# A change to a kernel

A Trainium2 kernel in Tile for eight cores. Each change is traced through the code before it is run; then its result is given, and at the end why.

## The inputs

From the reference program:

~~~python
D_MODEL = 1024
BATCH = 1
SEQ = 256
DEPTH = 1
DEC_BATCH = 1
DEC_SEQ = 1024
PAST_LEN = 128
H_RET = 4
DK_RET = 128
DV_RET = 128
RET_CHUNK = 128
H_HG = 4
DK_HG = 128
DV_HG = 128
HG_CHUNK = 64
N_EXPERTS = 16
CAPACITY_FACTOR = 2
D_EXPERT = 2048
ROPE_BASE = 10000.0
NORM_EPS = 1e-6
RET_QK = H_RET * DK_RET
RET_V = H_RET * DV_RET
HG_K = H_HG * DK_HG
HG_V = H_HG * DV_HG
COL_SIZES = [RET_QK, RET_QK, RET_V, RET_V, HG_K, HG_V, HG_K, HG_K, HG_V, D_MODEL, D_MODEL]
D_IN = int(sum(COL_SIZES))
kernel_name = "hybrid_bidir_retention_hgrn2_ec_moe"
_drawn_inputs = setup_float32
def setup_float32(seed: int = 0) -> dict:
    key = jax.random.key(0)
    ks = jax.random.split(key, 24)
    nrm = lambda k, shape, scale: jax.random.normal(k, shape, jnp.float32) * scale
    gain = lambda k, shape: 1.0 + 0.01 * jax.random.normal(k, shape, jnp.float32)
    L, D = DEPTH, D_MODEL
    return {
        "x_prompt": nrm(ks[0], (BATCH, SEQ, D), 1.0),
        "x_sample": nrm(ks[1], (DEC_BATCH, DEC_SEQ, D), 1.0),
        "c_prompt": nrm(ks[2], (BATCH, D), 1.0),
        "c_sample": nrm(ks[3], (DEC_BATCH, D), 1.0),
        "w_ada": nrm(ks[4], (L, D, 6 * D), 0.5 * D ** -0.5),
        "b_ada": nrm(ks[5], (L, 6 * D), 0.01),
        "g_pre1": gain(ks[6], (L, D)),
        "g_post1": gain(ks[7], (L, D)),
        "w_in": nrm(ks[8], (L, D, D_IN), D ** -0.5),
        "gn_ret": gain(ks[9], (L, RET_V)),
        "gn_hg": gain(ks[10], (L, HG_V)),
        "lb_logits": nrm(ks[11], (L + 1, HG_K), 0.5),
        "w_br_ret": nrm(ks[12], (L, RET_V, D), RET_V ** -0.5),
        "w_br_hg": nrm(ks[13], (L, HG_V, D), HG_V ** -0.5),
        "w_out": nrm(ks[14], (L, D, D), D ** -0.5),
        "g_pre2": gain(ks[15], (L, D)),
        "g_post2": gain(ks[16], (L, D)),
        "w_router": nrm(ks[17], (L, D, N_EXPERTS), D ** -0.5),
        "w_gate": nrm(ks[18], (L, N_EXPERTS, D, D_EXPERT), D ** -0.5),
        "w_up": nrm(ks[19], (L, N_EXPERTS, D, D_EXPERT), D ** -0.5),
        "w_down": nrm(ks[20], (L, N_EXPERTS, D_EXPERT, D), D_EXPERT ** -0.5),
    }
def setup_float32(seed=0):
    import zlib
    import numpy as np
    out = dict(_drawn_inputs(seed))
    spreads = {}
    factors = {'g_pre1': 2.843,
     'g_post1': 3.163,
     'gn_ret': 6.272,
     'gn_hg': 5.029,
     'g_pre2': 2.682,
     'g_post2': 8.0}
    for name, (base, spread) in spreads.items():
        noise = np.random.default_rng([zlib.crc32(name.encode()), seed]).standard_normal(out[name].shape)
        drawn = base * np.exp(spread * noise) if base else spread * noise
        out[name] = __import__('jax').numpy.asarray(drawn.astype(out[name].dtype))
    for name, factor in factors.items():
        out[name] = (out[name] * factor).astype(out[name].dtype)
    return out
def setup_inputs():
    return {k: jnp.asarray(v).astype(jnp.bfloat16) for k, v in setup_float32(0).items()}
~~~

## The kernel

This version passes the check below. Parts that the changes do not touch are left out, as marked.

~~~python
import numpy as np
from concourse import mybir, bass, tile
from concourse.kernels.custom_comms.mesh import tile_mesh_reducescatter_device
from concourse.kernels.custom_comms.operand import DstId, remote_transfer
from concourse.libnrt import (
    TRN2_NUM_CORES_PER_NODE,
    PhysicalAddress,
    get_dma_mask_from_physical,
    logical_to_physical_core_id,
)
F32 = mybir.dt.float32
BF = mybir.dt.bfloat16
F16 = mybir.dt.float16
I32 = mybir.dt.int32
I16 = mybir.dt.int16
A = mybir.AluOpType
AF = mybir.ActivationFunctionType
G8 = [list(range(8))]
EPS = 1e-6
NT = 1680
def input_shard_spec():
    e8 = (None, ("core_a", "core_b", "hbm"), None, None)
    return {
        "x_prompt": (None, "hbm", None),
        "x_sample": (None, "hbm", None),
        "w_gate": e8,
        "w_up": e8,
        "w_down": e8,
    }
def _tables():
    tab = np.zeros((8, 128, NT), np.float32)
    inv = 1.0 / (np.float32(10000.0) ** (np.arange(64, dtype=np.float32) / np.float32(64)))
    for pid in range(8):
# ... lines 34 to 37 left out
        T = tab[pid]
# ... lines 39 to 49 left out
        for n in range(4):
            T[:, 1665 + n] = np.exp(lg * 128 * (n if t else 3 - n))
        T[:, 1672] = np.exp(lg * (127 - i)) * sc
        T[:, 1673] = np.exp(lg * i) * sc
        T[:, 1674] = np.exp(lg * 128)
        T[:, 1675] = 1.0 if t else -1.0
        T[:, 1676] = -T[:, 1675]
    p = np.arange(128)
# ... lines 58 to 67 left out
    for g in range(8):
        R = 2 * (g % 4) + g // 4
# ... lines 70 to 85 left out
def kernel(tc, ins, outs):
# ... lines 87 to 95 left out
    V, S, PE, PO, SP = nc.vector, nc.scalar, nc.tensor, nc.gpsimd, nc.sync
    es = ExitStack()
    def ag(dst, src, pat):
        with tc.collective(replica_groups=G8, shared_outs=[dst], sems=1) as cc:
            inc = cc.remote_dma_broadcast_einops(dst, src, remote_sem=cc.sems[0], repeat=pat)
            cc.wait_inc(cc.sems[0], inc, acquire=[dst])
    def pair(dst, src):
        with tc.collective(replica_groups=G8, shared_outs=[dst], sems=2) as cc:
            passed = cc.remote_sem_update_broadcast(cc.sems[1]).ins
            for arm in tc.SwitchCoreId([mybir.EngineType.Pool], n=4 * TRN2_NUM_CORES_PER_NODE):
                _p2p(cc, arm, arm.logical ^ 1, [(src, dst, 8)])
            cc.wait_inc(cc.sems[0], 8, acquire=[dst])
            cc.wait_inc(cc.sems[1], passed.remote_sem_inc(), acquire=[dst])
    with es:
        per = es.enter_context(tc.tile_pool(name="per", bufs=1))
        ps = es.enter_context(tc.tile_pool(name="ps", bufs=1, space=bass.MemoryType.PSUM))
        w1s, mes, zes = ExitStack(), ExitStack(), ExitStack()
        w1 = w1s.enter_context(tc.tile_pool(name="w1", bufs=1, side="right"))
        wzp = zes.enter_context(tc.tile_pool(name="wzp", bufs=1, side="right"))
        fr = mes.enter_context(tc.tile_pool(name="fr", bufs=1))
        def pst(tag, bufs, shape=(128, 512), dt=F32):
            return ps.tile(list(shape), dt, name=tag, tag=tag, bufs=bufs)
        def psS(shape=(128, 512), dt=F32):
            return pst("s", 3, shape, dt)
        def psP(shape=(128, 512), dt=F32):
            return pst("p", 2, shape, dt)
        def mt(nme, shape=(128, 640), dt=F32, tag=None, bufs=1):
            return fr.tile(list(shape), dt, name=nme, tag=tag or nme, bufs=bufs)
# ... lines 124 to 128 left out
        S.dma_start(out=vr[96:97, :], in_=ins["gn_ret"][:, bass.ds(h * 128, 128)])
        SP.dma_start(out=vr[97:98, :], in_=ins["gn_hg"][:, bass.ds(h * 128, 128)])
        S.dma_start(out=vr[98:100, :], in_=ins["lb_logits"][:, bass.ds(h * 128, 128)])
        cst = per.tile([128, 514], F32, name="cst")
        PO.dma_start(out=cst[:], in_=cstd[:, :])
        IDF, ONF = cst[:, 0:128], cst[:, 128:256]
# ... lines 135 to 138 left out
        S.dma_start(out=wa[:, :, 0:256], in_=adv[:, :, bass.ds(pid * 256, 256)])
# ... lines 140 to 147 left out
        def lw(*nms):
            for nme in nms:
                SP.dma_start(out=wh[:, :, slot[nme], :], in_=wiv[:, :, bass.ds(h * 128 + gcol[nme], 128)])
        lw("ff")
        wz = wzp.tile([128, 8, 2048], BF, name="wz")
        wbr = w1.tile([128, 2, 4, 1024], BF, name="wbr")
        wo = w1.tile([128, 8, 1024], BF, name="wo")
        wr = per.tile([128, 8, 16], BF, name="wr")
        IDB = per.tile([128, 128], BF, name="IDB")
        V.tensor_copy(out=IDB[:], in_=IDF)
        IDH = per.tile([128, 128], F16, name="IDH")
        V.tensor_copy(out=IDH[:], in_=IDF)
        ONB = per.tile([128, 128], BF, name="ONB")
        V.tensor_copy(out=ONB[:], in_=ONF)
        ONS = per.tile([128, 128], BF, name="ONS")
        V.tensor_scalar(out=ONS[:], in0=ONF, scalar1=1.0 / 1024, scalar2=None, op0=A.mult)
        eps = per.tile([128, 1], F32, name="eps")
        V.memset(eps[:], EPS)
        pv = psP((128, 100), BF)
        PE.transpose(pv[:], vr[:], IDB[0:100, 0:100])
        vc = per.tile([128, 100], F32, name="vc")
# ... lines 169 to 171 left out
        S.activation(out=cs[:], in_=vc[:, 0:16], func=AF.Tanh, scale=0.5)
# ... lines 173 to 178 left out
        lb = per.tile([128, 4], F32, name="lb")
        V.tensor_tensor(out=lb[:, 3:4], in0=vc[:, 98:99], in1=vc[:, 99:100], op=A.subtract)
        S.activation(out=lb[:, 0:1], in_=lb[:, 3:4], func=AF.Tanh, scale=0.5)
# ... lines 182 to 184 left out
        FSC, NFSC, FBI = lb[:, 1:2], lb[:, 2:3], lb[:, 3:4]
        gq = per.tile([128, 2], F32, name="gq")
        V.tensor_scalar(out=gq[:], in0=vc[:, 96:98], scalar1=0.25, scalar2=None, op0=A.mult)
        mods = per.tile([128, 48, 2], F32, name="mods")
        def late_loads(pay):
            dep = pay[0:1, 0, 0:1]
            def ld(out, in_, corner):
                PO.tensor_copy(out=corner, in_=dep)
                SP.dma_start(out=out, in_=in_)
            def lwd(*nms):
                for nme in nms:
                    ld(wh[:, :, slot[nme], :], wiv[:, :, bass.ds(h * 128 + gcol[nme], 128)], wh[0:1, 0, slot[nme], 0:1])
# ... lines 197 to 209 left out
        def modpart(c0, n, m0):
            pm = psP((128, n, 4))
            for j in range(n):
                for k in range(8):
# ... lines 214 to 222 left out
            def take():
                V.tensor_tensor(out=mods[:, m0:m0 + 8 * n, :], in0=dst[:].rearrange("p r (n s) -> p (r n) s", s=2),
                                in1=vc[:, 48 + m0:48 + m0 + 8 * n].unsqueeze(2).to_broadcast([128, 8 * n, 2]), op=A.add)
            return take
        modpart(0, 2, 0)()
        s1 = per.tile([128, 8, 2], F32, name="s1")
        b82 = lambda x: x.unsqueeze(2).to_broadcast([128, 8, 2])
        V.scalar_tensor_tensor(out=s1[:], in0=mods[:, 8:16, :], scalar=1.0, in1=b82(gpre1), op0=A.add, op1=A.mult)
        sh1 = mods[:, 0:8, :]
# ... lines 232 to 234 left out
        for j in range(5):
            if j % 2:
                V.scalar_tensor_tensor(out=jk2[:], in0=xt[:, j, :], scalar=1.0, in1=xt[:, j, :], op0=A.mult, op1=A.mult, accum_out=ss[:, j:j + 1])
            else:
                S.activation(out=jk[:], in_=xt[:, j, :], func=AF.Square, accum_out=ss[:, j:j + 1])
        def rstd_small(dst, src, scale, n):
            S.activation(out=dst, in_=src, func=AF.Sqrt, scale=scale, bias=eps[0:n, :])
            V.reciprocal(out=dst, in_=dst)
# ... lines 243 to 250 left out
        DG = mt("DG", (128, 5, 2, 128), F16, tag="PB")
# ... lines 252 to 257 left out
        for kk in range(2):
            pp = psP((128, 4, 128))
            for k4 in range(4):
                k = kk * 4 + k4
                for i in range(2):
                    PE.matmul(pp[:, k4, :], xt[:, 0, k * 128:k * 128 + 128], DG[:, 0, i, :], start=(i == 0), stop=(i == 1))
            for k4 in range(4):
                k = kk * 4 + k4
                V.tensor_scalar(out=h32[:, k, :], in0=pp[:, k4, :], scalar1=s1[:, k, 0:1], scalar2=sh1[:, k, 0:1], op0=A.mult, op1=A.add)
        V.tensor_copy(out=hT[:, :, 0:128], in_=h32[:])
        V.tensor_tensor(out=hl[:], in0=h32[:], in1=hT[:, :, 0:128], op=A.subtract)
        for k in range(8):
            pq = psS()
            for j in range(4):
                for i in range(2):
                    PE.matmul(pq[:, j * 128:j * 128 + 128], xt[:, j + 1, k * 128:k * 128 + 128], DG[:, j + 1, i, :], start=(i == 0), stop=(i == 1))
            if k % 2 == 0:
                S.activation(out=hT[:, k, 128:640], in_=pq[:], func=AF.Identity, scale=s1[:, k, 1:2], bias=sh1[:, k, 1:2])
            else:
                V.tensor_scalar(out=hT[:, k, 128:640], in0=pq[:], scalar1=s1[:, k, 1:2], scalar2=sh1[:, k, 1:2], op0=A.mult, op1=A.add)
        ho = w1.tile([128, 8, 160], F16, name="ho")
        hol = w1.tile([128, 8, 32], F16, name="hol")
        V.tensor_copy(out=ho[:, :, 0:32], in_=hT[:, :, bass.ds(h * 32, 32)])
        V.tensor_copy(out=ho[:, :, 32:160], in_=hT[:, :, bass.ds(h * 128 + 128, 128)])
        V.tensor_copy(out=hol[:], in_=hl[:, :, bass.ds(h * 32, 32)])
        sz = w1.tile([128, 8, 2, 128], F16, name="sz")
        szp = w1.tile([128, 8, 2, 32], F32, name="szp")
        def zmm(m):
            return [p for p in zpieces(m)][-1]
        def zpieces(m):
            pz = psS((128, 2, 160))
            for br in range(2):
                c0 = br * 1024 + m * 128
                for k in range(8):
                    w = wz[:, k, c0:c0 + 128]
                    if k == 7:
                        PE.matmul(pz[:, br, 0:32], w, hol[:, k, :], start=False, stop=False)
                    PE.matmul(pz[:, br, :], w, ho[:, k, :], start=(k == 0), stop=(k == 7))
                    if k < 7:
                        PE.matmul(pz[:, br, 0:32], w, hol[:, k, :], start=False, stop=False)
                    if k % 2:
                        yield pz
        def zfill():
            for m in (1, 2):
                for pz in zpieces(m):
                    yield
                ztanh(m, pz)
        def ztanh(m, pz):
            S.activation(out=sz[:, m], in_=pz[:, :, 32:160], func=AF.Tanh, scale=0.5)
            S.activation(out=szp[:, m], in_=pz[:, :, 0:32], func=AF.Tanh, scale=0.5)
        def zproj(m):
            ztanh(m, zmm(m))
        def proj(nme):
            a, b = psS(), psP((128, 128))
            i = slot[nme]
            for k in range(8):
                w = wh[:, k, i, :]
                PE.matmul(a[:], w, hT[:, k, 128:640], start=(k == 0), stop=(k == 7))
                PE.matmul(b[:], w, hT[:, k, 0:128], start=(k == 0), stop=False)
                PE.matmul(b[:], w, hl[:, k, :], start=False, stop=(k == 7))
            return a, b
        def rot(nme, tag):
            a, b = proj(nme)
            r = mt("r" + nme, tag=tag)
            sw = mt("sw" + nme, tag="sw")
            for (o, src) in ((0, b), (128, a)):
                n = src.shape[-1]
                S.activation(out=sw[0:64, o:o + n], in_=src[64:128, :], func=AF.Copy)
                S.activation(out=sw[64:128, o:o + n], in_=src[0:64, :], func=AF.Copy)
                V.tensor_tensor(out=r[:, o:o + n], in0=src[:], in1=tab[:, o:o + n], op=A.mult)
            PO.tensor_tensor(out=sw[:], in0=sw[:], in1=tab[:, 640:1280], op=A.mult)
            V.tensor_tensor(out=r[:], in0=r[:], in1=sw[:], op=A.add)
            return r
        PP = mt("PP", (128, 2, 641))
        V.memset(PP[:, :, 0:1], 0.0)
        K1, sig, SG = {}, {}, {}
        for nme, sl in (("ff", 1), ("fb", 0)):
            a, b = proj(nme)
            sg = mt("sig" + nme)
            S.activation(out=sg[:, 0:128], in_=b[:], func=AF.Tanh, scale=0.5)
            S.activation(out=sg[:, 128:640], in_=a[:], func=AF.Tanh, scale=0.5)
            kx = mt("k" + nme)
            PO.tensor_scalar(out=kx[:], in0=sg[:], scalar1=NFSC, scalar2=FSC, op0=A.mult, op1=A.add)
            K1[sl], sig[sl] = kx, sg
        for nme in ("gr", "gh"):
            a, b = proj(nme)
            sg = mt("sg" + nme)
            for (o, src) in ((0, b), (128, a)):
                n = src.shape[-1]
                S.activation(out=sg[:, o:o + n], in_=src[:], func=AF.Tanh, scale=0.5)
                V.scalar_tensor_tensor(out=sg[:, o:o + n], in0=sg[:, o:o + n], scalar=1.0, in1=src[:], op0=A.add, op1=A.mult)
            SG[nme] = sg
        for sl in (1, 0):
            S.activation(out=sig[sl][:], in_=sig[sl][:], func=AF.Ln, scale=FSC, bias=FBI)
            V.tensor_tensor_scan(out=PP[:, sl, 1:641], data0=ONF[:, 0:1].to_broadcast([128, 640]), data1=sig[sl][:],
                                 initial=0.0, op0=A.mult, op1=A.add)
        take2 = modpart(256, 4, 16)
        Vc = mt("Vc", (128, 5, 128))
        In = mt("In", (128, 5, 128))
        VT = mt("VT", (128, 2, 5, 256), tag="wa")
        Vf, TB = VT[:, 0], VT[:, 1]
        vm = mt("vm", (128, 5))
        pns = []
        for j in range(5):
            pn = psS((128, 256))
            for k in range(8):
                w2 = wh[:, k, 1:3, :].rearrange("p a c -> p (a c)")
                PE.matmul(pn[:], hT[:, k, j * 128:j * 128 + 128], w2, start=(k == 0), stop=(k == 7 and j > 0))
                if j == 0:
                    PE.matmul(pn[:], hl[:, k, :], w2, start=False, stop=(k == 7))
            S.activation(out=Vc[:, j, :], in_=pn[:, 0:128], func=AF.Copy, accum_out=vm[:, j:j + 1])
            V.tensor_copy(out=In[:, j, :], in_=pn[:, 128:256])
        V.tensor_scalar(out=vm[:], in0=vm[:], scalar1=1.0 / 128, scalar2=None, op0=A.mult)
        V.tensor_tensor(out=Vc[:], in0=Vc[:], in1=vm[:].unsqueeze(2).to_broadcast([128, 5, 128]), op=A.subtract)
        V.tensor_scalar(out=Vf[:, :, 0:128], in0=Vc[:], scalar1=tab[:, 1672:1673], scalar2=None, op0=A.mult)
        V.tensor_scalar(out=Vf[:, :, 128:256], in0=Vc[:], scalar1=tab[:, 1673:1674], scalar2=None, op0=A.mult)
        kr = rot("kr", "kr")
        e1 = mt("e1", (128, 2, 10))
        e2 = mt("e2", (128, 2, 10))
        gg = mt("gg", (128, 2, 9))
        KH, QE = {}, {}
        for sl in (1, 0):
            Pz = PP[:, sl, :]
            mid = Pz[:, 32:640:64]
            d = mt(f"d{sl}")
            V.tensor_tensor(out=d[:].rearrange("p (c i) -> p c i", i=64),
                            in0=Pz[:, sl:sl + 640].rearrange("p (c i) -> p c i", i=64),
                            in1=mid.unsqueeze(2).to_broadcast([128, 10, 64]), op=A.subtract)
            dk = mt(f"dk{sl}")
            sgn = 1.0 if sl == 1 else -1.0
            if sl == 1:
                V.tensor_scalar(out=dk[:], in0=d[:], scalar1=-75.0, scalar2=None, op0=A.max)
                V.tensor_scalar(out=d[:], in0=d[:], scalar1=75.0, scalar2=None, op0=A.min)
            else:
                V.tensor_scalar(out=dk[:], in0=d[:], scalar1=75.0, scalar2=None, op0=A.min)
                V.tensor_scalar(out=d[:], in0=d[:], scalar1=-75.0, scalar2=None, op0=A.max)
            S.activation(out=dk[:], in_=dk[:], func=AF.Exp, scale=-sgn)
            S.activation(out=d[:], in_=d[:], func=AF.Exp, scale=sgn)
            PO.tensor_tensor(out=dk[:], in0=dk[:], in1=K1[sl][:], op=A.mult)
            KH[sl], QE[sl] = dk, d
        mid2 = PP[:, :, 32:640:64]
        V.tensor_tensor(out=e1[:], in0=mid2, in1=PP[:, :, 0:640:64], op=A.subtract)
        V.tensor_tensor(out=e2[:], in0=PP[:, :, 64:641:64], in1=mid2, op=A.subtract)
        V.tensor_tensor(out=gg[:], in0=PP[:, :, 96:640:64], in1=PP[:, :, 32:576:64], op=A.subtract)
        for e in (e1, e2, gg):
            S.activation(out=e[:], in_=e[:], func=AF.Exp)
        es.enter_context(tc.manual_schedule())
        a, b = proj("qh")
        qh = mt("qh", tag="kff")
        S.activation(out=qh[:, 0:128], in_=b[:], func=AF.Copy)
        S.activation(out=qh[:, 128:640], in_=a[:], func=AF.Copy)
        qr = rot("qr", "kfb")
        for sl in (1, 0):
            V.tensor_tensor(out=QE[sl][:], in0=QE[sl][:], in1=qh[:], op=A.mult)
        E = mt("E", (128, 2, 4, 128))
        KN = mt("KN", (128, 5, 128))
        for j in range(5):
            pk = psP((128, 128))
            PE.transpose(pk[:], kr[:, j * 128:j * 128 + 128], IDF)
            S.activation(out=KN[:, j, :], in_=pk[:], func=AF.Copy)
        RX = mt("RX", (128, 3, 640), tag="hT")
        Rf = RX[:, 0, :].rearrange("p (a b) -> p a b", a=5)
        h2v = lambda x: x.rearrange("p (c h i) -> p c h i", h=2, i=32)
        PO.memset(RX[:, 1:3, :], 0.0)
        for sl in (1, 0):
            PO.tensor_copy(out=h2v(RX[:, 2 - sl, :])[:, :, 1 - sl, :], in_=h2v(KH[sl][:])[:, :, 1 - sl, :])
        hm = mt("hm", (128, 2, 128), BF)
        PO.memset(hm[:], 0.0)
        for q in range(2):
            for b0 in (0, 64):
                PO.tensor_copy(out=hm[b0:b0 + 64, q, b0:b0 + 64], in_=cst[b0:b0 + 64, 256 + 64 * q:320 + 64 * q])
        Rb = mt("Rb", (128, 5, 128), tag="hl")
        for j in range(5):
            pk = psP((128, 256))
            PE.matmul(pk[:], KN[:, j, :], Vf[:, j, :], start=True, stop=True)
            S.activation(out=TB[:, j, :], in_=pk[:], func=AF.Copy)
        gC = tab[:, 1674:1675]
        V.tensor_copy(out=E[:, :, 0, :], in_=TB[:, 0, :].rearrange("p (a b) -> p a b", a=2))
        V.tensor_copy(out=Rf[:, 2, :], in_=TB[:, 1, 0:128])
        for j in (2, 3, 4):
            o = Rf[:, j + 1, :] if j < 4 else E[:, 0, 1, :]
            V.scalar_tensor_tensor(out=o, in0=Rf[:, j, :], scalar=gC, in1=TB[:, j, 0:128], op0=A.mult, op1=A.add)
        V.tensor_copy(out=Rb[:, 3, :], in_=TB[:, 4, 128:256])
        for j in (3, 2, 1):
            o = Rb[:, j - 1, :] if j > 1 else E[:, 1, 1, :]
            V.scalar_tensor_tensor(out=o, in0=Rb[:, j, :], scalar=gC, in1=TB[:, j, 128:256], op0=A.mult, op1=A.add)
        zproj(0)
        SS = mt("SS", (128, 2, 10, 128), tag="xt")
        kn = {}
        zf = zfill()
        for sl in (1, 0):
            kn[sl] = mt(f"kn{sl}", (128, 5, 128))
            for j in range(5):
                pk = psP((128, 128))
                PE.transpose(pk[:], KH[sl][:, j * 128:j * 128 + 128], IDF)
                next(zf, None)
                next(zf, None)
                if j % 2:
                    V.tensor_copy(out=kn[sl][:, j, :], in_=pk[:])
                else:
                    S.activation(out=kn[sl][:, j, :], in_=pk[:], func=AF.Copy)
        TP = [psP((128, 4, 128)) for _ in range(2)]
        TS = {1: [pst("ys", 2, (128, 4, 128)) for _ in range(2)], 0: [psS((128, 4, 128)) for _ in range(2)]}
        tmat = lambda sl, c: TP[c][:, sl, :] if c < 2 else TS[sl][c % 2][:, c // 2 - 1, :]
        for c in range(10):
            r = slice(64 * (c % 2), 64 * (c % 2) + 64)
            for sl in (1, 0):
                c_ = c if sl == 1 else (1 - c if c < 2 else 11 - c)
                r = slice(64 * (c_ % 2), 64 * (c_ % 2) + 64)
                PE.matmul(tmat(sl, c_), kn[sl][r, c_ // 2, :], In[r, c_ // 2, :], start=True, stop=True)
        PH2 = mt("PH2", (128, 5, 128), tag="sigff")
        pf = pst("yp", 1, (128, 4, 128))
        pb = psS((128, 4, 128))
        hsc = lambda sl, n: TP[1][:, 3 - sl, :] if n == 0 else (pb, pf)[sl][:, n - 1, :]
        def hscores(sl):
            for n in range(5):
                ks = slice(n * 128, n * 128 + 128)
                o, qe = h2v(hsc(sl, n)), h2v(QE[sl][:, ks])
                PE.matmul(o[:, :, sl, :], KH[sl][:, ks], qe[:, :, sl, :], start=True, stop=True)
                PE.matmul(o[:, :, 1 - sl, :], RX[:, 2 - sl, ks], qe[:, :, 1 - sl, :], start=True, stop=True)
        hscores(1)
        hscores(0)
        QBF = mt("QBF", (128, 2, 640), tag="wa")
        t5 = lambda o: tab[:, o:o + 128].unsqueeze(1).to_broadcast([128, 5, 128])
        v5 = lambda x: x.rearrange("p (a b) -> p a b", a=5)
        V.tensor_tensor(out=v5(QBF[:, 1, :]), in0=v5(qr[:]), in1=t5(1408), op=A.mult)
        V.tensor_tensor(out=v5(QBF[:, 0, :]), in0=v5(qr[:]), in1=t5(1536), op=A.mult)
        QC = mt("QC", tag="KN")
        PB = mt("PB", (128, 5, 128))
        st8 = {}
        for seg, cc_ in (("p", [0, 1]), ("s", list(range(2, 10)))):
            for n in range(len(cc_)):
                for sl in (1, 0):
                    c = cc_[n] if sl == 1 else cc_[-1 - n]
                    pk = tmat(sl, c)
                    U = mt(f"U{sl}", (128, 128), tag=f"U{sl}", bufs=2)
                    if n == 0:
                        V.tensor_copy(out=U[:], in_=pk)
                    else:
                        pc, pU = st8[sl]
                        gi = min(c, pc)
                        V.scalar_tensor_tensor(out=U[:], in0=pU[:], scalar=gg[:, sl, gi:gi + 1], in1=pk, op0=A.mult, op1=A.add)
                        S.activation(out=SS[:, sl, c, :], in_=pU[:], func=AF.Copy, scale=gg[:, sl, gi:gi + 1])
                    st8[sl] = (c, U)
                    if n == len(cc_) - 1:
                        ee = (e2 if sl == 1 else e1)[:, sl, c:c + 1]
                        V.tensor_scalar(out=E[:, 1 - sl, 2 + (seg == "s"), :], in0=U[:], scalar1=ee, scalar2=None, op0=A.mult)
            if seg == "p":
                V.tensor_tensor(out=v5(QC[:]), in0=v5(QBF[:, bass.ds(t, 1), :].rearrange("p a b -> p (a b)")),
                                in1=tab[:, 1664:1669].unsqueeze(2).to_broadcast([128, 5, 128]), op=A.mult)
                PPf = PP[:].rearrange("p a b -> p (a b)")
                rf = mt("rf", (128, 2))
                V.tensor_copy(out=rf[:, 0:1], in_=PPf[:, bass.ds(t * 513 + 128, 1)])
                V.tensor_copy(out=rf[:, 1:2], in_=PPf[:, bass.ds(t * 129 + 640, 1)])
                V.tensor_scalar(out=rf[:], in0=rf[:], scalar1=tab[:, 1676:1677], scalar2=None, op0=A.mult)
        snd = mt("snd", (128, 512), tag="kn0")
        V.tensor_copy(out=snd[:], in_=E[:, bass.ds(t, 1), :, :].rearrange("p a b c -> p (a b c)"))
        Sin = mt("Sin", (128, 4, 128))
        pair(Sin[:].rearrange("p a b -> p (a b)"), snd[:])
        pp = psS()
        pp0 = psP((128, 128))
        for j in range(5):
            o = pp0[:] if j == 0 else pp[:, (j - 1) * 128:j * 128]
            PE.matmul(o, kr[:, j * 128:j * 128 + 128], qr[:, j * 128:j * 128 + 128], start=True, stop=True)
        QCH = mt("QCH", tag="kn1")
        V.tensor_copy(out=QCH[:], in_=PPf[:, bass.ds(t * 642, 640)])
        S.activation(out=QCH[:, 0:128], in_=QCH[:, 0:128], func=AF.Exp, scale=tab[:, 1675:1676], bias=rf[:, 0:1])
        S.activation(out=QCH[:, 128:640], in_=QCH[:, 128:640], func=AF.Exp, scale=tab[:, 1675:1676], bias=rf[:, 1:2])
        for sl, o in ((1, PB), (0, PH2)):
            V.tensor_tensor(out=o[:, 0, :], in0=hsc(sl, 0), in1=hm[:, 1 - sl, :], op=A.mult)
            V.tensor_tensor(out=o[:, 1:5, :], in0=(pb, pf)[sl][:], in1=hm[:, 1 - sl, :].unsqueeze(1).to_broadcast([128, 4, 128]), op=A.mult)
        V.tensor_tensor(out=PB[:], in0=PB[:], in1=PH2[:], op=A.add)
        V.tensor_tensor(out=QCH[:], in0=QCH[:], in1=qh[:], op=A.mult)
        PT = mt("PT", (128, 5, 128), tag="sw")
        V.tensor_tensor(out=PT[:, 0, :], in0=pp0[:], in1=tab[:, 1280:1408], op=A.mult)
        V.tensor_tensor(out=PT[:, 1:5, :], in0=pp[:].rearrange("p (a b) -> p a b", a=4),
                        in1=tab[:, 1280:1408].unsqueeze(1).to_broadcast([128, 4, 128]), op=A.mult)
        zproj(3)
        yrs = pst("ys", 2)
        yhs = pst("ys", 2)
        yp = pst("yp", 1, (128, 256))
        yro = lambda j: yp[:, 0:128] if j == 0 else yrs[:, (j - 1) * 128:j * 128]
        yho = lambda j: yp[:, 128:256] if j == 0 else yhs[:, (j - 1) * 128:j * 128]
        for j in range(5):
            o, qs = yro(j), slice(j * 128, j * 128 + 128)
            PE.matmul(o, Vc[:, j, :], PT[:, j, :], start=True, stop=False)
            if j >= 2:
                PE.matmul(o, Rf[:, j, :], QBF[:, 1, qs], start=False, stop=False)
            if 1 <= j <= 3:
                PE.matmul(o, Rb[:, j, :], QBF[:, 0, qs], start=False, stop=False)
            PE.matmul(o, Sin[:, 0 if j == 0 else 1, :], QC[:, qs], start=False, stop=True)
        for n in range(5):
            o = yho(n)
            PE.matmul(o, In[:, n, :], PB[:, n, :], start=True, stop=False)
            for c in (2 * n, 2 * n + 1):
                qs = slice(c * 64, c * 64 + 64)
                oc = o[:, (c % 2) * 64:(c % 2) * 64 + 64]
                if c not in (0, 2):
                    PE.matmul(oc, SS[:, 1, c, :], QE[1][:, qs], start=False, stop=False)
                if c not in (1, 9):
                    PE.matmul(oc, SS[:, 0, c, :], QE[0][:, qs], start=False, stop=False)
            PE.matmul(o, Sin[:, 2 if n == 0 else 3, :], QCH[:, n * 128:n * 128 + 128], start=False, stop=True)
        yb = mt("yb", (128, 8, 384), F16, tag="wh")
        PO.memset(yb[:], 0.0)
        ybv = yb[:].rearrange("p (h t) f -> p t h f", t=2)[:, bass.ds(t, 1), :, :].rearrange("p a h f -> p (a h) f")
        RT = mt("RT", (128, 10))
        for m, (ys, po, nme) in enumerate(((yrs, 0, "gr"), (yhs, 128, "gh"))):
            sq = mt(f"sq{m}", (128, 640), BF, tag=("sigff", "sigfb")[m])
            S.activation(out=sq[:, 0:128], in_=yp[:, po:po + 128], func=AF.Square)
            S.activation(out=sq[:, 128:640], in_=ys[:], func=AF.Square)
            pr = psP((128, 5))
            for j in range(5):
                PE.matmul(pr[:, j:j + 1], sq[:, j * 128:j * 128 + 128], ONB[:, 0:1], start=True, stop=True)
            S.activation(out=RT[:, 5 * m:5 * m + 5], in_=pr[:], func=AF.Sqrt, scale=1.0 / 128, bias=eps[:])
            V.reciprocal(out=RT[:, 5 * m:5 * m + 5], in_=RT[:, 5 * m:5 * m + 5])
            if m == 0:
                z2 = zmm(4)
            sg = SG[nme]
            V.scalar_tensor_tensor(out=sg[:, 0:128], in0=sg[:, 0:128], scalar=gq[:, m:m + 1], in1=yp[:, po:po + 128], op0=A.mult, op1=A.mult)
            V.scalar_tensor_tensor(out=sg[:, 128:640], in0=sg[:, 128:640], scalar=gq[:, m:m + 1], in1=ys[:], op0=A.mult, op1=A.mult)
        ztanh(4, z2)
        for m, nme in enumerate(("gr", "gh")):
            pr = psS()
            pr0 = psP((128, 128))
            for j in range(5):
                o = pr0[:] if j == 0 else pr[:, (j - 1) * 128:j * 128]
                PE.matmul(o, RT[:, 5 * m + j:5 * m + j + 1].to_broadcast([128, 128]), IDF, start=True, stop=True)
            sg = SG[nme]
            h4 = lambda x: x.rearrange("p (h f) -> p h f", h=4)
            V.tensor_tensor(out=sg[:, 0:128], in0=sg[:, 0:128], in1=pr0[:], op=A.mult)
            yhi = mt(f"yhi{m}", (128, 128), F16, tag=f"U{m}", bufs=2)
            V.tensor_copy(out=yhi[:], in_=sg[:, 0:128])
            V.tensor_copy(out=ybv[:, :, m * 160:m * 160 + 32], in_=h4(yhi[:]))
            V.tensor_tensor(out=ybv[:, :, 320 + m * 32:352 + m * 32], in0=h4(sg[:, 0:128]), in1=h4(yhi[:]), op=A.subtract)
            V.tensor_tensor(out=ybv[:, :, m * 160 + 32:m * 160 + 160], in0=h4(sg[:, 128:640]), in1=h4(pr[:]), op=A.mult)
        zproj(5)
        zproj(6)
        yr = mt("yr", (128, 8, 384), F16, tag="xt")
        with tc.collective(replica_groups=G8, shared_outs=[yr[:]], sems=1) as cc:
            inc = cc.remote_dma_broadcast_einops(yr[:], yb[:], remote_sem=cc.sems[0], rearrange="R p S f -> S p R f")
            cc.wait_inc(cc.sems[0], inc, acquire=[yr[:]])
        xo = mt("xo", (128, 2, 1024), BF, tag="wa")
        SP.dma_start(out=xo[:, 0, :], in_=ins["x_sample"][0, bass.ds(h * 128, 128), :])
        SP.dma_start(out=xo[0:32, 1, :], in_=ins["x_prompt"][0, bass.ds(h * 32, 32), :])
        x1 = per.tile([128, 8, 160], F32, name="x1")
        pxs = psP((128, 8, 128), BF)
        pxp = psP((128, 8, 32), BF)
        for k in range(8):
            PE.transpose(pxs[:, k, :], xo[:, 0, k * 128:k * 128 + 128], IDB[:])
            PE.transpose(pxp[:, k, :], xo[0:32, 1, k * 128:k * 128 + 128], IDB[0:32, 0:32])
        S.activation(out=x1[:, :, 32:160], in_=pxs[:], func=AF.Copy)
        S.activation(out=x1[:, :, 0:32], in_=pxp[:], func=AF.Copy)
        take2()
        gp1 = per.tile([128, 8, 2], F32, name="gp1")
        V.tensor_tensor(out=gp1[:], in0=mods[:, 16:24, :], in1=b82(gpost1), op=A.mult)
        s2 = per.tile([128, 8, 2], F32, name="s2")
        V.scalar_tensor_tensor(out=s2[:], in0=mods[:, 32:40, :], scalar=1.0, in1=b82(gpre2), op0=A.add, op1=A.mult)
        gv = per.tile([128, 3, 8, 2], F16, name="gv")
        V.tensor_tensor(out=gv[:, 0], in0=mods[:, 40:48, :], in1=b82(gpost2), op=A.mult)
        V.tensor_copy(out=gv[:, 1], in_=mods[:, 24:32, :])
        V.tensor_tensor(out=gv[:, 2], in0=mods[:, 24:32, :], in1=gv[:, 1], op=A.subtract)
        wrs = per.tile([128, 2, 8, 16], F32, name="wrs")
        shw = per.tile([128, 2, 16], F32, name="shw")
        for s_ in range(2):
            V.scalar_tensor_tensor(out=wrs[:, 1 - s_], in0=wr[:], scalar=-1.0, in1=s2[:, :, s_:s_ + 1].to_broadcast([128, 8, 16]), op0=A.mult, op1=A.mult)
            px = psP((128, 16))
            for k in range(8):
                for i in (1, 2):
                    PE.matmul(px[:], gv[:, i, k, s_:s_ + 1].to_broadcast([128, 128]), wr[:, k, :], start=(k == 0 and i == 1), stop=(k == 7 and i == 2))
            V.tensor_scalar(out=shw[:, 1 - s_, :], in0=px[:], scalar1=-1.0, scalar2=None, op0=A.mult)
        zproj(7)
        zes.close()
        yo = w1.tile([128, 4, 384], F16, name="yo")
        V.tensor_copy(out=yo[:], in_=yr[:].rearrange("p (h t) f -> p t h f", t=2)[:, bass.ds(t, 1), :, :].rearrange("p a h f -> p (a h) f"))
        mes.close()
        ma = es.enter_context(tc.tile_pool(name="ma", bufs=1))
        x1n = ma.tile([128, 2, 1024], F32, name="x1n")
        gp2n = ma.tile([128, 2, 1024], F16, name="gp2n")
        chunks = {}
        def load_chunk(pool, tag, e, kind, q, dep=None):
            tl = pool.tile([128, 4096], BF, name=f"{kind}{e}{q}", tag=tag, bufs=1)
            if dep is not None:
                PO.tensor_copy(out=tl[0:1, 0:1], in_=dep)
            if kind == "d":
                v = tl[:].rearrange("p (k c) -> p k c", k=4)
                src = ins["w_down"][0, e].rearrange("(k p) c -> p k c", p=128)[:, q * 4:q * 4 + 4, :]
            else:
                v = tl[:].rearrange("p (k c) -> p k c", k=8)
                src = ins["w_gate" if kind == "g" else "w_up"][0, e].rearrange("(k p) c -> p k c", p=128)[:, :, q * 512:q * 512 + 512]
            SP.dma_start(out=v, in_=src)
            chunks[(e, kind, q)] = v
        rp = es.enter_context(tc.tile_pool(name="rp", bufs=1))
        rid = rp.tile([128, 1280], F16, name="rid")
        S.dma_start(out=rid[:], in_=ridd[:, :].to_broadcast([128, 1280]))
        bes = ExitStack()
        bp = bes.enter_context(tc.tile_pool(name="bp", bufs=1))
        for q in range(4):
            load_chunk(ma, f"c{2 * q}", 0, "g", q, yo[0:1, 0, 0:1])
            load_chunk(ma, f"c{2 * q + 1}", 0, "u", q, yo[0:1, 0, 0:1])
        mg = bp.tile([128, 8, 160], F16, name="mg")
        mgl = bp.tile([128, 8, 32], F16, name="mgl")
        mp = bp.tile([128, 8, 32], F32, name="mp")
        for m in range(8):
            pbk = psS((128, 2, 160))
            for br in range(2):
                for k in range(4):
                    w = wbr[:, br, k, m * 128:m * 128 + 128]
                    if k == 3:
                        PE.matmul(pbk[:, br, 0:32], w, yo[:, k, 320 + br * 32:352 + br * 32], start=False, stop=False)
                    PE.matmul(pbk[:, br, :], w, yo[:, k, br * 160:br * 160 + 160], start=(k == 0), stop=(k == 3))
                    if k < 3:
                        PE.matmul(pbk[:, br, 0:32], w, yo[:, k, 320 + br * 32:352 + br * 32], start=False, stop=False)
            gm = bp.tile([128, 2, 160], F32, name="gm", tag="gm", bufs=2)
            V.scalar_tensor_tensor(out=gm[:, :, 32:160], in0=sz[:, m], scalar=1.0, in1=pbk[:, :, 32:160], op0=A.add, op1=A.mult)
            V.scalar_tensor_tensor(out=gm[:, :, 0:32], in0=szp[:, m], scalar=1.0, in1=pbk[:, :, 0:32], op0=A.add, op1=A.mult)
            V.tensor_tensor(out=mg[:, m, :], in0=gm[:, 0, :], in1=gm[:, 1, :], op=A.add)
            PO.tensor_tensor(out=mp[:, m, :], in0=gm[:, 0, 0:32], in1=gm[:, 1, 0:32], op=A.add)
            PO.tensor_tensor(out=mgl[:, m, :], in0=mp[:, m, :], in1=mg[:, m, 0:32], op=A.subtract)
        def rows(i, dst, ss_=(0, 1)):
            for s_ in ss_:
                for k2 in range(2):
                    px = psS()
                    for k4 in range(4):
                        PE.matmul(px[:, k4 * 128:k4 * 128 + 128], gv[:, i, k2 * 4 + k4, s_:s_ + 1].to_broadcast([128, 128]), IDH[:], start=True, stop=True)
                    S.activation(out=dst[:, 1 - s_, k2 * 512:k2 * 512 + 512], in_=px[:], func=AF.Copy)
        zs = bp.tile([128, 8, 160], F32, name="zs")
        sq = bp.tile([128, 8, 160], BF, name="sq")
        pms = psP((128, 2))
        SEG = ((0, slice(0, 32)), (1, slice(32, 160)))
        for m in range(8):
            pz = psS((128, 160))
            for k in range(8):
                w = wo[:, k, m * 128:m * 128 + 128]
                if k == 7:
                    PE.matmul(pz[:, 0:32], w, mgl[:, k, :], start=False, stop=False)
                PE.matmul(pz[:], w, mg[:, k, :], start=(k == 0), stop=(k == 7))
                if k < 7:
                    PE.matmul(pz[:, 0:32], w, mgl[:, k, :], start=False, stop=False)
            S.activation(out=sq[:, m, :], in_=pz[:], func=AF.Square)
            for s_, c_ in SEG:
                V.tensor_scalar(out=zs[:, m, c_], in0=pz[:, c_], scalar1=gp1[:, m, s_:s_ + 1], scalar2=None, op0=A.mult)
        LH = (slice(32, 160), slice(0, 128))
        for i in range(2):
            for m in range(8):
                PE.matmul(pms[:, i:i + 1], sq[:, m, LH[i]], ONS[:, 0:1], start=(m == 0), stop=(m == 7))
        sh2n = bp.tile([128, 2, 1024], F16, name="sh2n")
        w1s.close()
        r2p = es.enter_context(tc.tile_pool(name="r2p", bufs=1, side="right"))
        r1 = bp.tile([128, 2], F32, name="r1")
        S.activation(out=r1[:], in_=pms[:], func=AF.Sqrt, bias=eps[:])
        V.reciprocal(out=r1[:], in_=r1[:])
        rows(1, sh2n, (0,))
        pr1 = psP((128, 160))
        PE.matmul(pr1[:, 32:160], r1[:, 0:1].to_broadcast([128, 128]), IDF, start=True, stop=True)
        PE.matmul(pr1[:, 0:32], r1[0:32, 1:2].to_broadcast([32, 128]), cst[0:32, 0:32], start=True, stop=True)
        rows(1, sh2n, (1,))
        x1h = bp.tile([128, 8, 160], F16, name="x1h")
# ... lines 715 to 727 left out
        af = per.tile([128, 2, 16], F32, name="af")
        h2n = bp.tile([128, 2, 1056], I16, name="h2n")
        sm = bp.tile([128, 4, 2], F32, name="sm")
        lg = bp.tile([128, 2, 16], F32, name="lg")
        psq = psP((128, 2))
        for i in range(2):
            for k in range(8):
                PE.matmul(psq[:, i:i + 1], sq[:, k, LH[i]], ONS[:, 0:1], start=(k == 0), stop=(k == 7))
        r2, mnl, sme = (sm[:, q, :] for q in range(3))
        b16 = lambda x: x.unsqueeze(2).to_broadcast([128, 2, 16])
        S.activation(out=r2, in_=psq[:], func=AF.Sqrt, bias=eps[:])
        S.activation(out=sm[:, 3, 0:1], in_=eps[:], func=AF.Exp)
# ... lines 740 to 744 left out
        S.activation(out=lg[:], in_=lg[:], func=AF.Exp, scale=-1.0)
        S.activation(out=sm[:, 3, 0:1], in_=eps[:], func=AF.Silu)
# ... lines 747 to 749 left out
        afa = per.tile([128, 8, 32], F32, name="afa")
        ag(afa[:], af[:].rearrange("p a b -> p (a b)"), "R p f -> S p R f")
        hall = nc.dram_tensor("hall", [1024, 1056], I16)
        halp = nc.dram_tensor("halp", [256, 1056], I16)
        pn = [psS((128, 1024), F16) for _ in range(2)]
        def h2rows(i):
            s_, c_ = SEG[1 - i]
            n = c_.stop - c_.start
            V.scalar_tensor_tensor(out=h2n[0:n, i, 0:1024].bitcast(BF), in0=pn[i][0:n, :], scalar=sm[0:n, 0, i:i + 1], in1=sh2n[0:n, i, :], op0=A.mult, op1=A.add)
            V.tensor_copy(out=h2n[0:n, i, 1024:1056].bitcast(F32), in_=af[0:n, i, :])
# ... lines 760 to 765 left out
        ams = rp.tile([128, 8, 2], F32, name="ams")
        amp = rp.tile([128, 2, 2], F32, name="amp")
# ... lines 768 to 779 left out
        junk = rp.tile([128, 1024], BF, name="junk")
        cnt = rp.tile([128, 8], F32, name="cnt")
        cnh = rp.tile([128, 8], F16, name="cnh")
        TID = rp.tile([128, 128], F32, name="TID")
        V.tensor_scalar(out=TID[:], in0=cst[:, 384:512], scalar1=1e-37, scalar2=None, op0=A.mult)
        PTs = [rp.tile([128, 1024], BF, name=f"PTs{j}") for j in range(2)]
        PTp = rp.tile([64, 256], BF, name="PTp")
        idx = rp.tile([128, 2, 3], F32, name="idx")
        idi = rp.tile([128, 2, 2], I32, name="idi")
        gat = rp.tile([128, 2, 2], F32, name="gat")
        xe = []
        def rank(j):
            row = rp.tile([128, 1280], F32, name="row", tag="row", bufs=1)
# ... lines 793 to 802 left out
            rk0, rk1 = pst("ys", 2), pst("ys", 2)
            rkp = psP((128, 256))
            def ranks(nt, a, o, c0_, blk):
                def close(g, cmp):
                    w = (nt - g) * 128
                    if g < nt - 1:
                        S.activation(out=junk[:, 128:w], in_=cmp[:, 128:w], func=AF.Identity, scale=-1.0, bias=ONF[:, 0:1], accum_out=cnt[:, c0_ + g:c0_ + g + 1])
                    for b0 in range(g // 4 * 4, nt, 4):
                        b, e = max(b0, g), min(b0 + 4, nt)
                        PE.matmul(blk(b, e), ONB[:], cmp[:, (b - g) * 128:(e - g) * 128], start=(g == 0), stop=False)
                prev = None
                for g in range(nt):
# ... lines 815 to 817 left out
                    prev = cmp = rp.tile([128, 1024], BF, name="cmp", tag="cmp", bufs=3)
# ... lines 819 to 830 left out
            jkk = rp.tile([128, 512], F32, name="jkk", tag="jkk", bufs=1)
            xg = rp.tile([128, 1056], I16, name=f"xg{j}", tag="xg", bufs=1)
            xgp = rp.tile([32, 1056], I16, name=f"xgp{j}", tag="xgp", bufs=1)
            pg = ranks(2, amp, 1024, 0, lambda b, e: rkp[:, b * 128:e * 128])
            sg = ranks(8, ams, 0, 1, lambda b, e: (rk0, rk1)[b // 4][:, b % 4 * 128:b % 4 * 128 + (e - b) * 128])
            for it in (pg, pg, sg, pg, sg, pg, sg):
                next(it)
# ... lines 838 to 859 left out
            px = psS((128, 8, 128), BF)
            pq = psP((128, 8, 32), BF)
            for k in range(8):
                PE.transpose(pq[:, k, :], xgp[:, k * 128:k * 128 + 128].bitcast(BF), IDB[0:32, 0:32])
            for k in range(8):
                PE.transpose(px[:, k, :], xg[:, k * 128:k * 128 + 128].bitcast(BF), IDB[:])
            xe_ = rp.tile([128, 8, 160], BF, name=f"xe{j}")
# ... lines 867 to 878 left out
        for k2 in range(2):
            px, pq = pst("yp", 1), psP()
            for k4 in range(4):
                k = k2 * 4 + k4
# ... lines 883 to 889 left out
        for _ in rk0g:
# ... lines 891 to 893 left out
        mo = es.enter_context(tc.tile_pool(name="mo", bufs=1))
# ... lines 895 to 903 left out
        yes = [mo.tile([128, 1024], BF, name=f"yes{j}") for j in range(2)]
        yep = mo.tile([64, 1024], BF, name="yep")
        act = mo.tile([128, 16, 160], BF, name="act")
        yT = mo.tile([128, 8, 160], BF, name="yT")
        CH = ((0, 512), (512, 256), (768, 256))
        xch = []
        fin = {}
        def combine(dh):
# ... lines 912 to 916 left out
            for q in range(nq):
                pc = psP((128, nb, dn))
                for b in range(nb):
                    tt = q * nb + b
# ... lines 921 to 924 left out
            for q in range(ns):
                pc = pst("ys", 2, (128, nb, dn))
                for b in range(nb):
                    R = q * nb + b
# ... lines 929 to 931 left out
                if dh == 0 and q in (3, 5, 7):
                    S.activation(out=snds[:, q * nb:q * nb + nb, :], in_=pc[:], func=AF.Copy)
                else:
                    V.tensor_copy(out=snds[:, q * nb:q * nb + nb, :], in_=pc[:])
                yield
# ... lines 937 to 941 left out
        r3 = mo.tile([128, 2, 4], F32, name="rms3")
        rr = mo.tile([128, 2], F32, name="rr")
        jf = mo.tile([128, 2, 1024], F32, name="jf")
        jq = mo.tile([128, 512], BF, name="jq")
        def finish(a, i, n):
            ds_ = slice(a * 512, a * 512 + 512)
            V.scalar_tensor_tensor(out=fo[a][0:n, i, :], in0=jf[0:n, i, ds_], scalar=rr[0:n, i:i + 1], in1=x1n[0:n, i, ds_], op0=A.mult, op1=A.add)
# ... lines 949 to 963 left out
        def down(j, m):
            pd = psS((128, 160))
            for f in range(16):
                PE.matmul(pd[:], chunks[(j, "d", f // 4)][:, f % 4, m * 128:m * 128 + 128], act[:, f, :], start=(f == 0), stop=(f == 15))
            S.activation(out=yT[:, m, :], in_=pd[:], func=AF.Copy)
        def natural(j, dh):
            d0, dn = CH[dh]
            nm, ds_ = dn // 128, slice(d0, d0 + dn)
            pj = slice(32 * j, 32 * j + 32)
            pt = psS((128, dn), BF)
            pt2 = psS((64, dn), BF)
            for m in range(nm):
                PE.transpose(pt2[pj, m * 128:m * 128 + 128], yT[:, d0 // 128 + m, 128:160], IDB[:])
            for m in range(nm):
                PE.transpose(pt[:, m * 128:m * 128 + 128], yT[:, d0 // 128 + m, 0:128], IDB[:])
            V.tensor_scalar(out=yep[pj, ds_], in0=pt2[pj, :], scalar1=gat[pj, j, 1:2], scalar2=None, op0=A.mult)
            V.tensor_scalar(out=yes[j][:, ds_], in0=pt[:], scalar1=gat[:, j, 0:1], scalar2=None, op0=A.mult)
        V.memset(r3[:], 0.0)
        for j in range(2):
# ... lines 983 to 985 left out
            for f in range(16):
# ... lines 987 to 991 left out
                sl_ = mo.tile([128, 160], F32, name="sl", tag="sl", bufs=2)
# ... lines 993 to 1004 left out
        fs = [ma.tile([128, 8, 512], BF, name=f"fs{a}", tag=f"c{a}", bufs=1) for a in range(2)]
        fp = [ma.tile([32, 8, 512], BF, name=f"fp{a}", tag=f"c{2 + a}", bufs=1) for a in range(2)]
        for x in fs + fp:
            PO.memset(x[:], 0.0)
        xt = [(r2p if i < 6 else mo).tile([(128, 32)[i % 2], 8 if i < 4 else 16, 512 if i < 4 else 256], BF, name=f"xt{i}", tag=f"r{i}", bufs=1) for i in range(8)]
        xch += [[x[:] for x in xt[0:4]], [x[:, 0:8] for x in xt[4:8]], [x[:, 8:16] for x in xt[4:8]]]
        S.activation(out=r3[0:1, 0, 3:4], in_=eps[0:1, :], func=AF.Sqrt)
        back = None
        for dh, (d0, dn) in enumerate(CH):
            for m in range(d0 // 128, (d0 + dn) // 128):
                down(1, m)
                if back:
                    for _ in range(2 if dh == 1 else 1):
                        next(back, None)
            natural(1, dh)
# ... lines 1020 to 1022 left out
        for _ in back:
# ... lines 1024 to 1026 left out
        fo = [ma.tile([128, 2, 512], BF, name=f"fo{a}", tag=f"c{4 + a}", bufs=1) for a in range(2)]
# ... lines 1028 to 1046 left out
~~~

## The check

Each version is built for the chip and then run in the instruction-level simulator with its race detector on. The run must end, and the outputs must be finite and agree with the reference within bounds. A version can fail by a data race, a semaphore race, a deadlock, NaN or inf, wrong values, a read of memory that it has not written, or a refusal by the build. The simulator fills memory that was never written with NaN and refuses most reads of bytes that still belong to an earlier tile. Tile gives a tile its slot at its first write; tiles of one tag take their slots in the order in which the code first writes them, while other ready work may be reordered; a deadlock over slots is found when the kernel is built. The race detector takes semaphore waits and drains, with what follows from them, as order. Queue order serves between TensorE's matmuls and transposes, except in the row-tile case below; on another engine it does not order a compute instruction's write after an earlier compute instruction's read, whatever the distance. It also counts as data races, when nothing orders them, two engines on one PSUM bank and 32-partition quadrant, reads included; two matmuls from different row tiles of one tiling mode into one bank and quadrant; and two Pool instructions in which different Q7 cores both read or both write the same 16 partitions, the cores being counted from each operand's start partition. A wait on an engine's compute instruction covers its earlier compute instructions. Most reads of SBUF or PSUM bytes last written under another tensor's name are refused, padding included.

## Change 1, to the kernel above

~~~diff
--- before.py
+++ after.py
@@ -456,9 +456,9 @@
                     V.tensor_copy(out=kn[sl][:, j, :], in_=pk[:])
                 else:
                     S.activation(out=kn[sl][:, j, :], in_=pk[:], func=AF.Copy)
-        TP = [psP((128, 4, 128)) for _ in range(2)]
+        TP, hj = psP((128, 4, 128)), psP((128, 2, 128))
         TS = {1: [pst("ys", 2, (128, 4, 128)) for _ in range(2)], 0: [psS((128, 4, 128)) for _ in range(2)]}
-        tmat = lambda sl, c: TP[c][:, sl, :] if c < 2 else TS[sl][c % 2][:, c // 2 - 1, :]
+        tmat = lambda sl, c: TP[:, 2 * c + sl, :] if c < 2 else TS[sl][c % 2][:, c // 2 - 1, :]
         for c in range(10):
             r = slice(64 * (c % 2), 64 * (c % 2) + 64)
             for sl in (1, 0):
@@ -468,7 +468,7 @@
         PH2 = mt("PH2", (128, 5, 128), tag="sigff")
         pf = pst("yp", 1, (128, 4, 128))
         pb = psS((128, 4, 128))
-        hsc = lambda sl, n: TP[1][:, 3 - sl, :] if n == 0 else (pb, pf)[sl][:, n - 1, :]
+        hsc = lambda sl, n: hj[:, sl, :] if n == 0 else (pb, pf)[sl][:, n - 1, :]
         def hscores(sl):
             for n in range(5):
                 ks = slice(n * 128, n * 128 + 128)
~~~

### Trace

1. The hunks, in order.
   - Hunk 1, allocation: `TP` was a list of two `psP((128, 4, 128))` tiles. It becomes one such tile, plus a new tile `hj` of shape (128, 2, 128). Both use tag "p" with 2 bufs.
   - Hunk 1, index: for c < 2, `tmat` goes from `TP[c][:, sl, :]` to `TP[:, 2 * c + sl, :]`.
   - Hunk 2: for n == 0, `hsc` goes from `TP[1][:, 3 - sl, :]` to `hj[:, sl, :]`.

2. Sizes and slots of tag "p". `TP` is 4·128·4 = 2048 bytes, exactly one bank. `hj` is 1024 bytes, padded to a bank. Two tiles of the tag existed here before and two exist now, so PSUM space is unchanged. Is the order of first writes sound? The last two `pk` tiles of the `kn[0]` loop (j = 3, 4) hold the two slots. `TP` is first written in the `for c in range(10)` loop, after the j = 3 copy frees its slot. `hj` is first written in `hscores(1)`, after the j = 4 copy. Both copies depend only on earlier transposes, so there is no cycle.

3. Later users of the tag. `pp0 = psP((128, 128))` needs `TP`'s slot. `TP`'s last readers are the prompt segment's Vector instructions, at n = 0 and n = 1, which precede `snd` and `pair`. They need only `TP`, `gg` and `U`. The next `psP` tile is `pr` in the m loop; it needs `hj`'s slot, freed by `V.tensor_tensor(out=o[:, 0, :], in0=hsc(sl, 0), ...)`. No wait runs backwards, so a slot deadlock is ruled out.

4. Indices of `tmat`. (c, sl) = (0,0), (0,1), (1,0), (1,1) give blocks 0, 1, 2, 3, all distinct and in range. The readers in the `st8` loop use the same lambda, so they read what was written. c = 2 and c = 9 still go to `TS[sl][c % 2]`, at blocks 0 and 3.

5. Indices of `hsc`. sl = 1 gives `hj[:, 1, :]` and sl = 0 gives `hj[:, 0, :]`. The two matmuls in `hscores` cover both 32-column halves of each 64 through `h2v`: `o[:, :, sl, :]` and `o[:, :, 1 - sl, :]`. All 128 columns of each block are therefore written before the mask multiply reads them. Nothing is left NaN.

6. Accumulation bits. Could four groups in one bank clear each other's sums? Every matmul into `TP` has `start=True, stop=True`. As the Trainium skill's PSUM page states, `first_mm` clears bits and not data, and nothing accumulates later in this bank. The values survive.

7. Row tiles in the `TP` bank. The writer is `PE.matmul(tmat(sl, c_), kn[sl][r, c_ // 2, :], In[r, c_ // 2, :], start=True, stop=True)` with `r = slice(64 * (c_ % 2), 64 * (c_ % 2) + 64)`. The contraction has 64 partitions, so the row tile starts at partition 0 for even `c_` and at 64 for odd `c_`. The first trips are:
   - c = 0, sl = 1: `c_` = 0, rows 0–63, `TP` block 1.
   - c = 0, sl = 0: `c_` = 1, rows 64–127, `TP` block 2.
   - c = 1, sl = 1: `c_` = 1, rows 64–127, block 3.
   - c = 1, sl = 0: `c_` = 0, rows 0–63, block 0.

   All four outputs span 128 partitions, so all four quadrants of the one `TP` bank are touched from both row tiles, in the same 64-row mode. In the old code `TP[c]` put row tile 0 in one bank and row tile 64 in the other.

8. Does anything order the first two? They are adjacent in the loop. The second can wait for the `kn[0][64:128, 0, :]` copy and for `In`. Those follow earlier transposes and projections, not the matmul at c = 0, sl = 1. No other engine reads `TP` between them, so no wait's history includes that matmul's completion. Queue order does not serve across row tiles. The Trainium skill's PSUM page says different row tiles may not access one bank at the same time and leaves the synchronisation to software. Disjoint columns do not help, since the conflict is by bank and quadrant. The generated dependencies give two TensorE instructions queue order only, so no wait is added.

9. The remaining trips. c = 2: sl = 1 has `c_` = 2 into `TS[1][0]`; sl = 0 has `c_` = 9 into `TS[0][1]`. c = 9: `c_` = 9 into `TS[1][1]` and `c_` = 2 into `TS[0][0]`. Parity still selects the bank, so these stay clean. The `hscores` matmuls contract over 128 partitions and now have a bank of their own for n = 0; no row-tile pair arises there.

10. Weighing. Slots, indices, coverage and accumulation flags all close. The one fault is the pair in steps 7 and 8, present on every schedule because the two matmuls are neighbours with no wait on each other. The forecast is a data race reported on the `TP` bank, between the matmuls at c = 0, sl = 1 and c = 0, sl = 0.

Verdict before the run: it fails with a data race (chance of passing: 4 in 100).

### Result

The version failed with a data race.

~~~text
concourse.bass_interp.WorkerRaceCondition: Worker process crashed during simulation: 3 (exit code 1), 4 (exit code 1), 5 (exit code 1), 6 (exit code 1), 7 (exit code 1), 8 (exit code 1)
Worker 3 raised bass_rust.PsumBankConflict: PSUM bank conflict (core 2): PE WRITE(p_949) and the earlier PE WRITE(p_949) both use PSUM bank 1, partitions 0-31, and nothing orders them: the earlier instruction is PE instruction #903 and engine PE is only synchronized with PE instructions through #901. PSUM collision: two Tensor Engine matmuls from different row tiles (stationary operands at SBUF partitions 0 and 64, tiling mode 64x128) write the same PSUM bank quadrant (partitions 0-127 and 0-127) without ordering. The PE array runs different row tiles of one tiling mode concurrently; on trn2 t [cut]
Prior Instruction I-955 :  PE Matmult wait:S[DVE_88]>=100 out=[dt.float32@p_949_set+128:[[512, 128], [1, 128]]] in=[dt.float32@In_559_set:[[640, 64], [1, 128]], dt.float32@kn1_847_set:[[640, 64], [1, 128]]] start_tensor_calc=True stop_tensor_calc=True tile_size=(64, 128) tile_position=(0, 0)  layer=timed_kernel
Current Instruction I-956 :  PE Matmult out=[dt.float32@p_949_set+256:[[512, 128], [1, 128]]] in=[dt.float32@In_559_set+40960:[[640, 64], [1, 128]], dt.float32@kn0_907_set+40960:[[640, 64], [1, 128]]] start_tensor_calc=True stop_tensor_calc=True tile_size=(64, 128) tile_position=(64, 0)  layer=timed_kernel
Prior Instruction Traceback:
File "kernel.py", line 467, in kernel
PE.matmul(tmat(sl, c_), kn[sl][r, c_ // 2, :], In[r, c_ // 2, :], start=True, stop=True)
Current Instruction Traceback:
File "kernel.py", line 467, in kernel
PE.ma
~~~

## Trying a fix

Steps 7 and 8 found this fault. `p_949` is the new `TP`: I-955 writes at +128, block 1, for c = 0, sl = 1 at tile position (0, 0), and I-956 writes at +256, block 2, for c = 0, sl = 0 at (64, 0). PE was synchronized only through #901, before #903.

~~~diff
--- before.py
+++ after.py
@@ -463,7 +463,10 @@
             r = slice(64 * (c % 2), 64 * (c % 2) + 64)
             for sl in (1, 0):
-                c_ = c if sl == 1 else (1 - c if c < 2 else 11 - c)
+                c_ = c if sl == 1 or c < 2 else 11 - c
                 r = slice(64 * (c_ % 2), 64 * (c_ % 2) + 64)
                 PE.matmul(tmat(sl, c_), kn[sl][r, c_ // 2, :], In[r, c_ // 2, :], start=True, stop=True)
+            if c == 0:
+                rf = mt("rf", (128, 2))
+                V.tensor_copy(out=rf[:], in_=TP[:].rearrange("p a b -> p (a b)")[:, 127:129])
         PH2 = mt("PH2", (128, 5, 128), tag="sigff")
         pf = pst("yp", 1, (128, 4, 128))
@@ -507,5 +510,4 @@
                                 in1=tab[:, 1664:1669].unsqueeze(2).to_broadcast([128, 5, 128]), op=A.mult)
                 PPf = PP[:].rearrange("p a b -> p (a b)")
-                rf = mt("rf", (128, 2))
                 V.tensor_copy(out=rf[:, 0:1], in_=PPf[:, bass.ds(t * 513 + 128, 1)])
                 V.tensor_copy(out=rf[:, 1:2], in_=PPf[:, bass.ds(t * 129 + 640, 1)])
~~~

Both row-0 products now come first, in blocks 1 and 0. The Vector copy reads columns 127 and 128, one from each block, so it waits for both. The row-64 products write the same bank, so Tile should make them wait for that copy. `TP` and `hj` keep their banks; `rf` is only allocated earlier and fully rewritten before use. The risk is that the bank-level dependency covers only overlapping columns, which would leave the fault in place. Chance of passing: 87 in 100.

The patched version passed the check.

The run confirms that with the products of rows 0–63 first and one Vector copy between, the `TP` writes of the two row tiles are ordered; it was not run on a chip. The patch cures the fault and keeps `TP` and `hj` as changed. It gives up the overlap of the two row tiles at c < 2 and adds a copy whose result is overwritten. A bank per row tile, as in `TP[c]` before, would also serve. No hunk was tested alone.

## Why change 1 failed

Row tiles of one tiling mode run concurrently and may not write one PSUM bank and quadrant unordered; the stated check and the Trainium skill's PSUM page give the rule. Before the change, `TP[c][:, sl, :]` gave each row tile its own bank. A chip would be exposed too: that page measured error 1004 for this pairing at 4 or more fp32 columns, and each output here has 128. This kernel on a chip: not run.

The trace in hindsight. The forecast was right. Step 7 decided it by listing row tile and block for the four prompt writes, and step 8 by finding nothing that orders the first two. Step 10 is too narrow in calling that pair the one fault: nothing orders either write of rows 0–63 against either write of rows 64–127, which makes four pairs, and the message stops at the first. The failing run confirms step 8, since the second matmul carries no wait. The slot reasoning of steps 2 and 3 was borne out by that run only as far as the build; the patched version, which keeps both tiles and their slots, then ran to the end with `pp0` and `pr` in use.

To carry over. When a change packs matmul outputs from several PSUM tiles into one, list each writer's stationary start partition beside its bank. Writes from two row tiles of one tiling mode to one bank quadrant must be ordered by a wait or a drain, directly or through another engine, whatever their columns.
